# A change to a kernel

A Trainium2 kernel in raw Bass. Each change is traced through the code before it is run; then its result is given, and at the end why.

## The inputs

From the reference program:

~~~python
D_MODEL = 1024
BATCH = 1
SEQ = 256
DEPTH = 2
DEC_BATCH = 1
DEC_SEQ = 64
PAST_LEN = 256
CHUNK = 64
EPS = 1e-6
F32 = jnp.float32
D_RNN = 512
RNN_BLOCKS = 8
RNN_BLOCK = D_RNN // RNN_BLOCKS
CONV_W = 4
LRU_C = 8.0
D_POOL = 512
POOL_WINDOWS = (2, 4, 8, 16)
POOL_GROUPS = 4
POOL_GROUP = D_POOL // POOL_GROUPS
POOL_HIST = 15
N_HEADS = 8
HEAD_DIM = 64
ROT_DIM = HEAD_DIM // 4
ROPE_THETA = 500000.0
D_ATT = N_HEADS * 2 * HEAD_DIM
Q_BLOCK = 128
N_BRANCH = 3
IN_COLS = 2 * D_RNN + D_POOL + 3 * D_ATT + N_BRANCH * D_MODEL
PEER_HEADS = 8
D_KEY = 256
N_KEYS = 128
N_EXPERTS = N_KEYS * N_KEYS
PEER_TOPK = 16
PEER_BLOCK = 256
kernel_name = 'hybrid_rglru_pool_diffattn_peer_stream_step'
~~~

The reference program's inputs, by name, type and shape:

~~~text
x_prompt: float32 [1, 256, 1024]
x_sample: float32 [1, 64, 1024]
cache_k: float32 [2, 1, 256, 8, 2, 64]
cache_v: float32 [2, 1, 256, 8, 128]
state_conv: float32 [2, 1, 3, 512]
state_lru: float32 [2, 1, 512]
state_pool: float32 [2, 1, 15, 512]
norm1_g: float32 [2, 1024]
w_in: float32 [2, 1024, 7680]
conv_w: float32 [2, 4, 512]
conv_b: float32 [2, 512]
lru_wa: float32 [2, 8, 64, 64]
lru_ba: float32 [2, 512]
lru_wx: float32 [2, 8, 64, 64]
lru_bx: float32 [2, 512]
lru_L: float32 [2, 512]
pool_w: float32 [2, 4, 128, 128]
pool_scale: float32 [2, 512]
lam_q1: float32 [2, 64]
lam_k1: float32 [2, 64]
lam_q2: float32 [2, 64]
lam_k2: float32 [2, 64]
subln_g: float32 [2, 128]
proj_a: float32 [2, 512, 1024]
proj_b: float32 [2, 512, 1024]
proj_c: float32 [2, 1024, 1024]
w_out: float32 [2, 1024, 1024]
norm2_g: float32 [2, 1024]
peer_wq: float32 [2, 1024, 2048]
peer_subkeys: float32 [2, 2, 128, 128]
peer_u: float32 [2, 16384, 1024]
peer_v: float32 [2, 16384, 1024]
final_g: float32 [1024]
~~~

## The kernel

This version passes the check below. Parts that the changes do not touch are left out, as marked.

~~~python
from contextlib import ExitStack
import numpy as np
import concourse.bass as bass
from concourse import mybir
F32 = mybir.dt.float32
U32 = mybir.dt.uint32
ALU = mybir.AluOpType
ACT = mybir.ActivationFunctionType
AX_X = mybir.AxisListType.X
P = 128
DEPTH, D_MODEL, SEQ, DEC_SEQ, PAST = 2, 1024, 256, 64, 256
TOK = SEQ + DEC_SEQ
TILES = 3
TOKD = TILES * P
KC = D_MODEL // P
D_RNN = D_POOL = 512
RC = D_RNN // P
CONV_W, POOL_HIST, CHUNK = 4, 15, 64
HEADS, HD = 8, 64
HW = 2 * HD
ROT = HD // 8
N_BRANCH = 3
COL_Q = 2 * D_RNN + D_POOL
COL_G = COL_Q + 3 * HEADS * HW
# ... lines 25 to 28 left out
FAR = -1e30
LOW = -3e38
SCALE = HD ** -0.5
# ... lines 32 to 37 left out
ROW = dict(conv_state=0, pool_state=3, lru_state=18, conv_w=19, conv_b=23, lru_ba=24, lru_bx=25,
# ... lines 39 to 87 left out
class Signal:
    def __init__(self, sem, per_layer, unit=1, start=0):
# ... lines 90 to 100 stand in the diff
    with ctx:
        def sb(name, shape, dt=F32):
            return ctx.enter_context(nc.sbuf_tensor(name, shape, dt))
        started = []
        def signal(name, per_layer, unit=1, start=0):
            s = Signal(ctx.enter_context(nc.semaphore(name)), per_layer, unit, start)
            if start:
                started.append(s)
            return s
        def landing(name, per_layer):
            return signal(name, per_layer, 16)
# ... lines 112 to 114 left out
            def cut(*shape, at=None):
                n = int(np.prod(shape))
                a = used[0] if at is None else at
                assert a + n <= size, (name, a, n)
                used[0] = a + n
                v = t[:, a:a + n]
                names = "abc"[:len(shape)]
                if len(shape) > 1:
                    v = v.rearrange(f"p ({' '.join(names)}) -> p {' '.join(names)}",
                                    **{names[i]: shape[i] for i in range(len(shape))})
                return v
            return cut
        X = sb("X", [P, TILES, D_MODEL])
        HT = sb("HT", [P, KC, TOKD])
# ... lines 129 to 132 left out
        cut = parts("YT_SALL", 16 * TOK)
# ... lines 134 to 139 left out
        cut = parts("WQKV_E", 2 * KC * 3 * HW)
        WQKV = cut(2, KC * 3 * HW)
        WQKV = [WQKV[:, i, :].rearrange("p (c n) -> p c n", c=KC) for i in range(2)]
# ... lines 143 to 149 left out
        cut = parts("MIX_RINGS", 8 * ROW_UV)
# ... lines 151 to 161 left out
        XQ = cut(RC, XQ_W)
# ... lines 163 to 182 stand in the diff
        LAMV = cut(4, HD)
        POOLW = cut(RC, P)
        PT = sb("PT", [P, RC, NROW])
# ... lines 186 to 194 left out
        neg_lam = sb("neg_lam", [P, 1])
        LCON = sb("LCON", [P, 3])
        SUBG = sb("SUBG", [P, 1])
        QS = sb("QS", [P, 2, TOKD])
        ident = sb("ident", [P, P])
# ... lines 200 to 206 stand in the diff
        rstd = sb("rstd", [P, TILES])
# ... lines 208 to 219 stand in the diff
        rec = sb("rec", [P, TILES, 2])
# ... lines 221 to 238 left out
        ps = ctx.enter_context(nc.psum_tensor("ps", [P, 8 * 512], F32))
        def bank(i, a=0, b=512):
            return ps[:, i * 512 + a:i * 512 + b]
        setup = signal("setup", 0)
        loaded_x = landing("loaded_x", 0)
        loaded_t = landing("loaded_t", 0)
        gain_in = landing("gain_in", 2)
# ... lines 246 to 253 stand in the diff
        par_sb = signal("par_sb", 2)
# ... lines 255 to 275 left out
        so_ready = signal("so_ready", 1)
# ... lines 277 to 293 stand in the diff
        pta_ps = signal("pta_ps", HEADS)
        ptb_ps = signal("ptb_ps", HEADS)
        pta_ev = signal("pta_ev", HEADS, start=1)
        ptb_ev = signal("ptb_ev", HEADS, start=1)
        att_done = signal("att_done", HEADS, start=1)
        cache_free = signal("cache_free", HEADS, start=2)
        o_ev = signal("o_ev", HEADS, start=1)
# ... lines 301 to 340 left out
        shifted = signal("shifted", 2)
# ... lines 342 to 347 stand in the diff
            def row(name, n=1):
                return rows[ROW[name]:ROW[name] + n, :]
# ... lines 350 to 381 left out
        def _(sp):
            for t in range(2):
                sp.dma_start(X[:, t, :], x_prompt[0, t * P:(t + 1) * P, :]).then_inc(loaded_x.sem, 16)
            sp.dma_start(X[0:CHUNK, 2, :], x_sample[0]).then_inc(loaded_x.sem, 16)
            sp.dma_start(X[CHUNK:P, 2, :], x_sample[0]).then_inc(loaded_x.sem, 16)
# ... lines 387 to 396 left out
            with sp.Fori(0, DEPTH) as l:
# ... lines 398 to 406 left out
                for dst, src in loads:
                    sp.dma_start(dst, src).then_inc(small_in.sem, 16)
                for u in range(1, 3 * HB):
# ... lines 410 to 428 stand in the diff
                sp.nop(nofuse=True)
                sp.dma_start(G, gains[bass.ds(l * 2 + 1, 1)].rearrange("a d -> (a d)").partition_broadcast(P))\
# ... lines 431 to 436 left out
                def half(i, src):
# ... lines 438 to 443 left out
                sp.wait_ge(*kv_stored.at(l, HEADS))
# ... lines 445 to 451 left out
                def chunk_weights(c):
                    dc = c // 2
                    for i in CHUNK_W[c % 2]:
# ... lines 455 to 459 left out
                        half(i, merge_w[l, i, BLOCK_OF[dc]]).then_inc(half_in[i].sem, 16)
# ... lines 461 to 489 left out
            sp.dma_start(y_sample[0], HN[2][0:DEC_SEQ, :]).then_inc(stored.sem, 16)
            sp.wait_ge(stored.sem, 3 * 16)
        @block.gpsimd
        def _(pool):
            for s in started:
                pool.sem_inc(s.sem, s.start)
            pool.memset(ident[:, :], 0.0).then_inc(setup.sem, 1)
            pool.memset(twins[:, :], 0.0).then_inc(setup.sem, 1)
            pool.memset(rows[:, :], 0.0).then_inc(setup.sem, 1)
# ... lines 499 to 512 left out
            pool.dma_start(ROTT[:, :, :, :], rot_table.rearrange("t p a r -> p t a r"))\
# ... lines 514 to 542 stand in the diff
                t, first = ORDER[n][0], GROUP * STEPS.index((n, 0))
                pool.wait_ge(*idx_ready.at(l, n + 1))
                for j in range(PICKS_T[t]):
                    p = first + j
                    r = SLOT_OF[p]
                    if NTH[p] == 0:
# ... lines 549 to 552 left out
                        if r == 10:
                            pool.wait_ge(*half_used[4].at(l, KC))
# ... lines 555 to 560 left out
                    pool.nop(nofuse=True)
# ... lines 562 to 570 stand in the diff
                                   (lru_prompt[l], ST_LP, 1), (lru_sample[l], ST_LS, 1)):
# ... lines 572 to 579 left out
        def _(pe):
            pe.wait_ge(setup.sem, 13)
            def norm_turn(l, n, tiles):
                for t in tiles:
                    pe.wait_ge(*hn_ready.at(l, n * TILES + t + 1))
                    for a in range(TURNS):
# ... lines 586 to 588 left out
                        for c in range(KC // TURNS):
                            i = pe.transpose(bank(TURN_BANK[n][t] + a, c * P, (c + 1) * P),
# ... lines 591 to 612 stand in the diff
                for c in range(KC):
# ... lines 614 to 713 left out
            def rest_scores(l, h):
                pe.wait_ge(*pq_ev.at(l, PH + h + 1))
                for k in range(2):
                    for t in range(2):
# ... lines 718 to 777 stand in the diff
                t = ORDER[STEPS[s][0]][0]
# ... lines 779 to 794 left out
            with pe.Fori(0, DEPTH) as l:
# ... lines 796 to 818 left out
                for c in range(RC):
                    for j, wt in enumerate((BDA, BDX)):
                        if c >= 1:
                            pe.wait_ge(*sig_ev.at(l, 2 * c - 1 + j))
                        pe.matmul(bank(6 + j, 0, XC_W), wt[:, c, :], XC[:, c, :],
# ... lines 824 to 830 stand in the diff
# ... lines 831 to 841 left out
# ... lines 842 to 852 stand in the diff
                for hh in range(HEADS):
# ... lines 854 to 860 stand in the diff
# ... lines 861 to 926 left out
        def _(act):
# ... lines 928 to 935 left out
            def turned(l, n, tiles):
                for t in tiles:
                    for a in range(TURNS):
                        act.wait_ge(*nt_ps.at(l, (n * TILES + t) * TURNS + a + 1))
# ... lines 940 to 973 stand in the diff
                act.activation(GEX[:, half, :], BSM[:, :], ACT.Exp, accum_out=GSM[:, half:half + 1])\
# ... lines 975 to 987 left out
            with act.Fori(0, DEPTH) as l:
# ... lines 989 to 1004 left out
                act.activation(LE[:, :], LD[:, :], ACT.Exp).then_inc(lam_exp.sem, 1)
# ... lines 1006 to 1008 left out
                act.activation(spt[:, 2, :], spt[:, 1, :], ACT.Ln, bias=1.0).then_inc(sp_ln.sem, 1)
# ... lines 1010 to 1012 left out
                for c in range(RC):
                    for j, (dst, row) in enumerate(((RG, "lru_ba"), (IG, "lru_bx"))):
                        act.wait_ge(*bd_ps.at(l, 2 * c + j + 1))
                        act.activation(dst[:, c, :], bank(6 + j, 0, XC_W), ACT.Sigmoid,
                                       bias=PT[:, c, ROW[row]:ROW[row] + 1]).then_inc(sig_ev.sem, 1)
# ... lines 1018 to 1025 left out
                act.drain().then_inc(decay.sem, 1)
# ... lines 1027 to 1043 stand in the diff
                def gates(u):
# ... lines 1045 to 1050 left out
                for hh in range(HEADS):
                    act.wait_ge(*yt_ps.at(l, hh + 1))
# ... lines 1053 to 1068 left out
                def first_queries(h):
                    act.wait_ge(*pq_ps.at(l, h + 1))
                    act.activation(QS[:, :, 0:P], two(bank(7, 0, 2 * P)), ACT.Copy).then_inc(pq_ev.sem, 1)
# ... lines 1072 to 1147 left out
        def _(dve):
            dve.wait_ge(setup.sem, 13)
            dve.wait_ge(loaded_x.sem, 4 * 16)
            def fence():
                dve.drain()
            def normed(l, n, t):
                dve.wait_ge(*sq_done.at(l, n * TILES + t + 1))
                dve.reciprocal(rstd[:, t:t + 1], sd[:, t:t + 1])
                fence()
# ... lines 1157 to 1205 stand in the diff
                dve.tensor_copy(STG, lists(t, h))
# ... lines 1207 to 1342 left out
            with dve.Fori(0, DEPTH) as l:
# ... lines 1344 to 1440 left out
                dve.tensor_copy(SO[:, :, ST_LS:ST_LS + 1], RG[:, :, XC_W - 1:XC_W])
# ... lines 1442 to 1453 stand in the diff
                dve.reciprocal(sso[:, :, :], rso[:, :, :])
# ... lines 1455 to 1459 left out
                for u in range(GB):
# ... lines 1461 to 1469 left out
                    dve.tensor_tensor(M0[:, u * UNIT:(u + 1) * UNIT], sg[0], sg[2], ALU.add).then_inc(m0_ev.sem, 1)
                for n in range(GB):
                    dve.wait_ge(*xa_ps.at(l, n + 1))
                    x = X[:, 0, n * UNIT:(n + 1) * UNIT]
                    dve.tensor_tensor(x, x, bank(n, 0, UNIT), ALU.add).then_inc(xa_ev.sem, 1)
# ... lines 1475 to 1520 left out
                normed(l + 1, 0, 2)
# ... lines 1522 to 1528 stand in the diff
_OUTS = [(1, 256, 1024), (1, 64, 1024),
         (2, 1, 256, 8, 2, 64), (2, 1, 256, 8, 128), (2, 1, 3, 512), (2, 1, 512), (2, 1, 15, 512),
         (2, 1, 64, 8, 2, 64), (2, 1, 64, 8, 128), (2, 1, 3, 512), (2, 1, 512), (2, 1, 15, 512)]
def constants():
# ... lines 1533 to 1539 stand in the diff
    lam = [0.8 - 0.6 * np.exp(-0.3 * l) for l in range(DEPTH)]
    lc = np.array([[x, 1.0 - x, l * N_EXPERTS] for l, x in enumerate(lam)], np.float32)
    return {"rot_table": rot, "pool_inv": pool_inv, "layer_consts": lc}
def kernel(**inputs):
# ... lines 1544 to 1549 left out
    rows = {"peer_uv": _np.concatenate([inputs["peer_u"], inputs["peer_v"]], axis=-1)}
# ... lines 1551 to 1555 left out
    rows["gains"] = _np.concatenate([*(inputs[n][l:l + 1] for l in range(DEPTH) for n in ("norm1_g", "norm2_g")),
                                     inputs["final_g"].reshape(1, D_MODEL)])
# ... lines 1558 to 1563 stand in the diff
        args.append(nc.dram_tensor(f"in_{name}_dram", a.shape, _mybir.dt.from_np(a.dtype), kind="ExternalInput").ap())
    for i, shape in enumerate(_OUTS):
# ... lines 1566 to 1569 left out
~~~

## The check

Each version is built for the chip and then run in the instruction-level simulator with its race detector on. The run must end, and the outputs must be finite and agree with the reference within bounds. A version can fail by a data race, a semaphore race, a deadlock, NaN or inf, wrong values, a read of memory that it has not written, or a refusal by the build. The simulator fills memory that was never written with NaN and refuses most reads of bytes that still belong to an earlier tile. The race detector takes semaphore waits and drains, with what follows from them, as order. Queue order serves between TensorE's matmuls and transposes, except in the row-tile case below; on another engine it does not order a compute instruction's write after an earlier compute instruction's read, whatever the distance. It also counts as data races, when nothing orders them, two engines on one PSUM bank and 32-partition quadrant, reads included; two matmuls from different row tiles of one tiling mode into one bank and quadrant; and two Pool instructions in which different Q7 cores both read or both write the same 16 partitions, the cores being counted from each operand's start partition. A wait on an engine's compute instruction covers its earlier compute instructions. Most reads of SBUF or PSUM bytes last written under another tensor's name are refused, padding included.

## Change 1, to the kernel above

~~~diff
--- before.py
+++ after.py
@@ -90,11 +90,12 @@
         self.sem, self.per_layer, self.unit, self.start = sem, per_layer, unit, start
     def at(self, l, n):
         return self.sem, (l * self.per_layer + n) * self.unit + self.start
-def build(nc, x_prompt, x_sample, cache_k, cache_v, state_conv, state_lru, state_pool,
+def build(nc, x_prompt, x_sample, cache_v, state_conv, state_lru, state_pool,
           w_in, conv_w, conv_b, lru_wa, lru_ba, lru_wx, lru_bx, lru_L,
           pool_w, pool_scale, lam_q1, lam_k1, lam_q2, lam_k2, subln_g,
           peer_subkeys,
           rot_table, pool_inv, layer_consts, peer_uv, gains, merge_w, out_w, query_w,
+          qkv_w, past_k,
           y_prompt, y_sample, k_prompt, v_prompt, conv_prompt, lru_prompt, pool_prompt,
           k_sample, v_sample, conv_sample, lru_sample, pool_sample):
     ctx = ExitStack()
@@ -163,20 +164,21 @@
         S1 = cut(RC, XQ_W)
         S2 = cut(RC, XQ_W)
         OALL = cut(TILES, HEADS, HW)
-        ZH = cut(2, TILES * 3 * HW)
-        ZH = [ZH[:, i, :].rearrange("p (t n) -> p t n", t=TILES) for i in range(2)]
+        ZH = cut(2, 2, 3 * HW)
+        ZH = [ZH[:, i] for i in range(2)]
+        ZS = cut(2, 3 * HW)
         SUMS = [(S1, S2)[c % 2][:, c, :] for c in range(RC)]
         POOL_PARTS = ((POOL_HIST, SEQ, 0), (XQ_S + POOL_HIST, DEC_SEQ, SEQ))
         MT = cut(KC, 2 * P, at=0)
         SGA = cut(2, N_BRANCH, UNIT, at=3 * ROW_UV)
         M0 = cut(D_MODEL, at=4 * ROW_UV)
         MT0 = cut(KC, P)
-        QT = cut(2, TOKD, at=0)
-        KT = cut(2 * PAST + P)
+        QT = cut(TOKD, at=0)
+        KT = cut(TOKD)
         PR = [cut(2, P), cut(2, 2 * P), cut(2, PAST + DEC_SEQ)]
         PC = [cut(P), cut(2 * P), cut(3 * P)]
         PTA = cut(3 * P)
-        PTB = cut(3 * P)
+        PTB = cut(3 * CHUNK)
         SQ = cut(TILES, HW)
         rows = cut(D_RNN, at=10672)
         SKR = cut(2, NK)
@@ -200,7 +202,7 @@
         twins = sb("twins", [P, P])
         eps_c = sb("eps_c", [P, 1])
         iota16 = sb("iota16", [P, TOPK])
-        ROTT = sb("ROTT", [P, TILES, 2, ROT])
+        ROTT = sb("ROTT", [P, TILES, 2, 2 * ROT])
         PINV = sb("PINV", [P, 4, TOK])
         ss = sb("ss", [P, TILES])
         sd = sb("sd", [P, TILES])
@@ -208,12 +210,12 @@
         sso = sb("sso", [P, TILES, HEADS])
         rso = sb("rso", [P, TILES, HEADS])
         CKV = GC[:, D_MODEL:ROW_UV].rearrange("p (i a t e) -> p i a t e", i=2, a=2, t=2)
-        CK = [CKV[:, i, 0] for i in range(2)]
+        CK = [CKV[:, i, 0].rearrange("p t e -> p (t e)") for i in range(2)]
         CV = [CKV[:, i, 1] for i in range(2)]
         DG = GC[:, D_MODEL:D_MODEL + N_DG * CHUNK].rearrange("p (n c) -> p n c", n=N_DG)
         SG = sb("SG", [P, N_BRANCH, REST])
         HOT = sb("HOT", [P, 2, TOPK * TOPK])
-        rot_a = sb("rot_a", [P, 4, TILES, 4, ROT])
+        rot_a = sb("rot_a", [P, 2, 2, 4, 2 * ROT])
         mxs = sb("mxs", [P, TILES, 2])
         nb = sb("nb", [P, TILES, 2])
         sme = sb("sme", [P, TILES, 2])
@@ -246,8 +248,7 @@
         gain_used = signal("gain_used", 2)
         w_in_slot = [landing(f"w_in_slot{i}", SLOT_USES[i]) for i in range(SLOTS)]
         w_used = [signal(f"w_used{i}", SLOT_USES[i], start=1) for i in range(SLOTS)]
-        qkv_in = [landing(f"qkv_in{i}", 3 * HEADS // 2) for i in range(2)]
-        qkv_used = [signal(f"qkv_used{i}", HEADS // 2, start=1) for i in range(2)]
+        qkv_in = [landing(f"qkv_in{i}", HEADS // 2) for i in range(2)]
         cache_in = [landing(f"cache_in{i}", 2 * HEADS // 2) for i in range(2)]
         layer_done = signal("layer_done", 4, start=1)
         par_ps = signal("par_ps", 2)
@@ -277,17 +278,17 @@
         so_ps = signal("so_ps", 1)
         so_sb = signal("so_sb", 1)
         so_out = landing("so_out", 6)
-        z_ps = signal("z_ps", TILES * HEADS)
-        z_ev = signal("z_ev", TILES * HEADS)
-        rot_mul = signal("rot_mul", 4 * HEADS)
-        rot_done = signal("rot_done", 2 * HEADS, start=1)
-        kv_out = [landing(f"kv_out{i}", 4 * HEADS // 2) for i in range(2)]
+        z_ps = signal("z_ps", 6 * HEADS // 2)
+        z_ev = signal("z_ev", 5 * HEADS // 2)
+        rot_mul = signal("rot_mul", 2 * 3 * HEADS // 2)
+        rot_done = signal("rot_done", 2 * 3 * HEADS // 2)
+        kv_out = [landing(f"kv_out{i}", (6, 2)[i] * HEADS // 2) for i in range(2)]
         kv_stored = signal("kv_stored", HEADS, start=1)
         qt_ps = signal("qt_ps", HEADS)
-        qt_ev = signal("qt_ev", 2 * HEADS)
+        qt_ev = signal("qt_ev", HEADS)
         kt_ps = signal("kt_ps", HEADS)
         kt_ev = signal("kt_ev", HEADS)
-        s_ps = signal("s_ps", TILES * HEADS)
+        s_ps = signal("s_ps", 2 * TILES * HEADS)
         nb_ready = signal("nb_ready", TILES * HEADS)
         ex_done = signal("ex_done", 2 * TILES * HEADS, start=1)
         p_ready = signal("p_ready", TILES * HEADS)
@@ -342,6 +343,14 @@
         acc_clear = signal("acc_clear", TILES)
         y_ready = signal("y_ready", 0)
         stored = landing("stored", 0)
+        def turn(h, t):
+            return 5 * (h // 2) + (t if t == 2 else t + 3 * (h % 2))
+        def products(h, t):
+            n = turn(h, t)
+            return n + 1 + (n + 3) // 5
+        def scores(t, m):
+            a = ps[:, ((3, 7), (4, 6), (5, 2))[t][m] * 512:][:, 0:(P, 2 * P, PAST + DEC_SEQ)[t]]
+            return a if t < 2 else a[0:DEC_SEQ]
         def bcast(row):
             return row.partition_broadcast(P)
         def small_loads(l):
@@ -410,19 +419,18 @@
                     ff_unit(u)
                 sp.wait_ge(*nt_ev.at(l, TILES * TURNS))
                 sp.nop(nofuse=True)
-                with sp.Fori(0, HEADS // 2) as g:
+                for g in range(HEADS // 2):
                     for par in range(2):
                         h = g * 2 + par
-                        sp.wait_ge(*qkv_used[par].at(l, g))
-                        for part in range(3):
-                            col = COL_Q + part * HEADS * HW + h * HW
-                            sp.dma_start(
-                                WQKV[par][:, :, part * HW:(part + 1) * HW],
-                                w_in[l, :, bass.ds(col, HW)].rearrange("(c p) n -> p c n", p=P))\
-                                .then_inc(qkv_in[par].sem, 16)
+                        if g:
+                            sp.wait_ge(*z_ps.at(l, products(h - 2, 1 if par else 2)))
+                            sp.nop(nofuse=True)
+                        sp.dma_start(WQKV[par].rearrange("p c n -> p (c n)"), qkv_w[l, h]).then_inc(qkv_in[par].sem, 16)
+                    for par in range(2):
+                        h = g * 2 + par
                         sp.wait_ge(*cache_free.at(l, h - 1))
-                        sp.dma_start(CK[par], cache_k[l, 0, :, h].rearrange("(t p) m d -> p t (m d)", p=P))\
-                            .then_inc(cache_in[par].sem, 16)
+                        sp.nop(nofuse=True)
+                        sp.dma_start(CK[par], past_k[l, h]).then_inc(cache_in[par].sem, 16)
                         sp.dma_start(CV[par], cache_v[l, 0, :, h].rearrange("(t p) e -> p t e", p=P))\
                             .then_inc(cache_in[par].sem, 16)
                 sp.wait_ge(*gain_used.at(l, 1))
@@ -514,29 +522,46 @@
                 .then_inc(loaded_t.sem, 16)
             pool.dma_start(PINV[:, :, :], pool_inv.partition_broadcast(P)).then_inc(loaded_t.sem, 16)
             pool.wait_ge(loaded_t.sem, 2 * 16)
-            def rotary(l, h_before, par):
-                h = h_before * 2 + par
-                z = ZH[par][:, :, 0:2 * HW].rearrange("p t (m d) -> p t m d", m=4)
-                x1, x2 = z[:, :, :, 0:ROT], z[:, :, :, ROT:2 * ROT]
-                cos = ROTT[:, :, 0, :].unsqueeze(2).to_broadcast([P, TILES, 4, ROT])
-                sin = ROTT[:, :, 1, :].unsqueeze(2).to_broadcast([P, TILES, 4, ROT])
-                pool.wait_ge(*z_ev.at(l, h * TILES + TILES))
-                pool.wait_ge(*rot_done.at(l, h * 2))
-                for n, (a, b) in enumerate(((x1, cos), (x2, sin), (x2, cos), (x1, sin))):
-                    pool.tensor_tensor(rot_a[:, n], a, b, ALU.mult).then_inc(rot_mul.sem, 1)
-                pool.wait_ge(*rot_mul.at(l, h * 4 + 4))
-                pool.tensor_tensor(x1, rot_a[:, 0], rot_a[:, 1], ALU.subtract).then_inc(rot_done.sem, 1)
-                pool.tensor_tensor(x2, rot_a[:, 2], rot_a[:, 3], ALU.add).then_inc(rot_done.sem, 1)
-                pool.wait_ge(*rot_done.at(l, h * 2 + 2))
+            def rotate(l, n, z, table):
+                tiles = z.shape[1]
+                z = z[:, :, 0:2 * HW].rearrange("p t (m d) -> p t m d", m=4)
+                a = [rot_a[:, i, 0:tiles] for i in range(2)]
+                if n:
+                    pool.wait_ge(*rot_done.at(l, 2 * n))
+                    pool.nop(nofuse=True)
+                for i in range(2):
+                    factor = table[:, :, i, :].unsqueeze(2).to_broadcast([P, tiles, 4, 2 * ROT])
+                    pool.tensor_tensor(a[i], z[:, :, :, 0:2 * ROT], factor, ALU.mult).then_inc(rot_mul.sem, 1)
+                pool.wait_ge(*rot_mul.at(l, 2 * n + 2))
+                pool.nop(nofuse=True)
+                pool.tensor_tensor(z[:, :, :, 0:ROT], a[0][:, :, :, 0:ROT], a[1][:, :, :, ROT:2 * ROT], ALU.subtract)\
+                    .then_inc(rot_done.sem, 1)
+                pool.tensor_tensor(z[:, :, :, ROT:2 * ROT], a[0][:, :, :, ROT:2 * ROT], a[1][:, :, :, 0:ROT], ALU.add)\
+                    .then_inc(rot_done.sem, 1)
+            def rotary(l, h):
+                g, par = divmod(h, 2)
                 kcol, vcol = slice(HW, 2 * HW), slice(2 * HW, 3 * HW)
+                pool.wait_ge(*z_ev.at(l, turn(h, 1) + 1))
+                pool.nop(nofuse=True)
+                rotate(l, 3 * g + 2 * par, ZH[par], ROTT[:, 0:2])
+                if par == 0:
+                    pool.wait_ge(*z_ev.at(l, turn(h, 2) + 1))
+                    pool.nop(nofuse=True)
+                    rotate(l, 3 * g + 1, ZS[:, g % 2:g % 2 + 1, :], ROTT[:, 2:3])
+                pool.wait_ge(*rot_done.at(l, 2 * (3 * g + 2 * par) + (2 if par else 4)))
+                pool.nop(nofuse=True)
                 pool.dma_start(k_prompt[l, 0, :, h].rearrange("(t p) m d -> p t (m d)", p=P),
-                               ZH[par][:, 0:2, kcol]).then_inc(kv_out[par].sem, 16)
+                               ZH[par][:, :, kcol]).then_inc(kv_out[par].sem, 16)
                 pool.dma_start(v_prompt[l, 0, :, h].rearrange("(t p) e -> p t e", p=P),
-                               ZH[par][:, 0:2, vcol]).then_inc(kv_out[par].sem, 16)
-                pool.dma_start(k_sample[l, 0, :, h].rearrange("p m d -> p (m d)"),
-                               ZH[par][0:DEC_SEQ, 2, kcol]).then_inc(kv_out[par].sem, 16)
-                pool.dma_start(v_sample[l, 0, :, h], ZH[par][0:DEC_SEQ, 2, vcol]).then_inc(kv_out[par].sem, 16)
-                pool.wait_ge(*kv_out[par].at(l, h_before * 4 + 4))
+                               ZH[par][:, :, vcol]).then_inc(kv_out[par].sem, 16)
+                if par == 0:
+                    for i in range(2):
+                        r = slice(i * DEC_SEQ, (i + 1) * DEC_SEQ)
+                        pool.dma_start(k_sample[l, 0, :, h + i].rearrange("p m d -> p (m d)"), ZS[r, g % 2, kcol])\
+                            .then_inc(kv_out[par].sem, 16)
+                        pool.dma_start(v_sample[l, 0, :, h + i], ZS[r, g % 2, vcol]).then_inc(kv_out[par].sem, 16)
+                pool.wait_ge(*kv_out[par].at(l, (6, 2)[par] * (g + 1)))
+                pool.nop(nofuse=True)
                 pool.sem_inc(kv_stored.sem, 1)
             table = peer_uv.rearrange("l e d -> (l e) d")
             def gathers(l, n):
@@ -562,9 +587,8 @@
                     pool.indirect_dma_start(UV[r], None, table, bass.IndirectOffsetOnAxis(IDX[:, n % 2, j:j + 1], 0))\
                         .then_inc(uv_in[r].sem, 16)
             with pool.Fori(0, DEPTH) as l:
-                with pool.Fori(0, HEADS // 2) as g:
-                    for par in range(2):
-                        rotary(l, g, par)
+                for h in range(HEADS):
+                    rotary(l, h)
                 pool.wait_ge(*so_sb.at(l, 1))
                 for dst, at, n in ((conv_prompt[l, 0], ST_CP, CONV_HIST), (pool_prompt[l, 0], ST_PP, POOL_HIST),
                                    (conv_sample[l, 0], ST_CS, CONV_HIST), (pool_sample[l, 0], ST_PS, POOL_HIST),
@@ -591,22 +615,30 @@
                                              HN[t][:, (a * KC // TURNS + c) * P:(a * KC // TURNS + c + 1) * P],
                                              ident[:, :])
                         i.then_inc(nt_ps.sem, 1)
-            def qkv(l, h, par, tiles):
-                for t in tiles:
-                    if t == 0:
-                        pe.wait_ge(*qkv_in[par].at(l, (h - par) // 2 * 3 + 3) if isinstance(h, int)
-                                   else (qkv_in[par].sem, (l * (3 * HEADS // 2) + (h[0] * 3 + 3)) * 16))
-                    n = None
-                    hh = h if isinstance(h, int) else h[0] * 2 + h[1]
-                    b = (par * TILES + t) % 2
-                    if not (isinstance(h, int) and h == 0 and t < 2):
-                        pe.wait_ge(*z_ev.at(l, hh * TILES + (t - 1)))
-                    for c in range(KC):
-                        i = pe.matmul(bank(b, 0, 3 * HW), HT[:, c, t * P:(t + 1) * P], WQKV[par][:, c, :],
+            def qkv(l, h, t, cs=range(KC)):
+                n, par = turn(h, t), h % 2
+                if cs[0] == 0:
+                    pe.wait_ge(*qkv_in[par].at(l, h // 2 + 1))
+                    if t == 2:
+                        pe.nop(nofuse=True)
+                        pe.wait_ge(*qkv_in[1].at(l, h // 2 + 1))
+                    if n >= 2:
+                        pe.nop(nofuse=True)
+                        pe.wait_ge(*z_ev.at(l, n - 1))
+                    pe.nop(nofuse=True)
+                for c in cs:
+                    if t < 2:
+                        i = pe.matmul(bank(n % 2, 0, 3 * HW), HT[:, c, t * P:(t + 1) * P], WQKV[par][:, c, :],
                                       start=c == 0, stop=c == KC - 1)
-                    i.then_inc(z_ps.sem, 1)
-                    if t == TILES - 1:
-                        pe.drain().then_inc(qkv_used[par].sem, 1)
+                        if c == KC - 1:
+                            i.then_inc(z_ps.sem, 1)
+                    else:
+                        for k in range(2):
+                            i = pe.matmul(bank(n % 2, 0, 3 * HW)[k * CHUNK:(k + 1) * CHUNK],
+                                          HT[:, c, SEQ:SEQ + DEC_SEQ], WQKV[k][:, c, :],
+                                          start=c == 0, stop=c == KC - 1, skip_group_check=True)
+                            if c == KC - 1:
+                                i.then_inc(z_ps.sem, 1)
             def gate(l, u, b):
                 pe.wait_ge(*sga_ev.at(l, u * N_BRANCH + (b + 1 - N_BRANCH)))
                 pe.wait_ge(*w_in_slot[b].at(l, FF_USES[b] + u + 1))
@@ -718,60 +750,92 @@
                         i = pe.matmul(bank(5 + 2 * (h % 2), (2 * k + t) * P, (2 * k + t + 1) * P),
                                       QS[:, k, t * P:(t + 1) * P], SKT[:, k, :], start=True, stop=True)
                 i.then_inc(sc_ps.sem, 1)
-            def head(l, g, par, nxt):
-                h = g * 2 + par
+            def head(l, h):
+                g, par = divmod(h, 2)
                 z = ZH[par]
-                pe.wait_ge(*rot_done.at(l, h * 2 + 2))
+                zs = ZS[:, g % 2, :]
+                half = slice(par * DEC_SEQ, (par + 1) * DEC_SEQ)
+                pe.wait_ge(*rot_done.at(l, 2 * (3 * g + 2 * par + 1)))
+                pe.nop(nofuse=True)
                 pe.wait_ge(*ex_done.at(l, h * 2 * TILES))
-                for t in range(TILES):
+                pe.nop(nofuse=True)
+                for t in range(2):
                     i = pe.transpose(bank(2, t * P, (t + 1) * P), z[:, t, 0:HW], ident[:, :])
-                i.then_inc(qt_ps.sem, 1)
+                if par:
+                    i.then_inc(qt_ps.sem, 1)
                 pe.wait_ge(*pta_ev.at(l, h))
-                for t in range(TILES):
-                    pe.transpose(bank(3, t * P, (t + 1) * P), z[:, t, HW:2 * HW], ident[:, :])
-                pe.wait_ge(cache_in[par].sem, (l * HEADS + (g * 2 + 2)) * 16)
+                pe.nop(nofuse=True)
                 for t in range(2):
-                    i = pe.transpose(bank(5, t * P, (t + 1) * P), CK[par][:, t, :], ident[:, :])
-                i.then_inc(kt_ps.sem, 1)
-                if nxt:
-                    qkv(l, nxt, 1 - par, [0])
-                pe.wait_ge(*qt_ev.at(l, h * 2 + 2))
+                    i = pe.transpose(bank(3, t * P, (t + 1) * P), z[:, t, HW:2 * HW], ident[:, :])
+                if par:
+                    i.then_inc(kt_ps.sem, 1)
+                else:
+                    pe.wait_ge(*rot_done.at(l, 2 * (3 * g + 2)))
+                    pe.nop(nofuse=True)
+                    pe.transpose(bank(2, 2 * P, 3 * P), zs[:, 0:HW], ident[:, :]).then_inc(qt_ps.sem, 1)
+                    pe.transpose(bank(3, 2 * P, 3 * P), zs[:, HW:2 * HW], ident[:, :]).then_inc(kt_ps.sem, 1)
+                if h + 1 < HEADS:
+                    qkv(l, h + 1, 0, range(KC // 2))
+                pe.wait_ge(*qt_ev.at(l, h + 1))
+                pe.nop(nofuse=True)
                 pe.wait_ge(*kt_ev.at(l, h + 1))
+                pe.nop(nofuse=True)
                 pe.wait_ge(*ptb_ev.at(l, h))
+                pe.nop(nofuse=True)
+                pe.wait_ge(*o_ev.at(l, h))
+                pe.nop(nofuse=True)
+                d = [slice(m * HD, (m + 1) * HD) for m in range(2)]
                 for t in range(2):
-                    n = (t + 1) * P
                     for m in range(2):
-                        out = bank(4 if t == 0 else 6, m * n, (m + 1) * n)
-                        i = pe.matmul(out, QT[:, m, t * P:(t + 1) * P], KT[:, 0:n], start=True, stop=True)
-                    i.then_inc(s_ps.sem, 1)
-                for m in range(2):
-                    i = pe.matmul(bank(5 if m == 0 else 2, 0, PAST + DEC_SEQ), QT[:, m, 2 * P:3 * P],
-                                  KT[:, SEQ:SEQ + PAST + DEC_SEQ], start=True, stop=True)
-                i.then_inc(s_ps.sem, 1)
-                if nxt:
-                    qkv(l, nxt, 1 - par, [1, 2])
+                        pe.matmul(scores(t, m), QT[d[m], t * P:(t + 1) * P], KT[d[m], 0:(t + 1) * P],
+                                  start=True, stop=True, skip_group_check=True).then_inc(s_ps.sem, 1)
+                pe.wait_ge(*cache_in[par].at(l, 2 * g + 2))
+                pe.nop(nofuse=True)
+                for past in (1, 0):
+                    for m in range(2):
+                        i = pe.matmul(scores(2, m)[:, slice(0, PAST) if past else slice(PAST, PAST + DEC_SEQ)],
+                                      QT[d[m], SEQ + par * DEC_SEQ:SEQ + (par + 1) * DEC_SEQ],
+                                      CK[par][d[m], :] if past else
+                                      KT[d[m], SEQ + par * DEC_SEQ:SEQ + (par + 1) * DEC_SEQ],
+                                      start=True, stop=True, skip_group_check=True)
+                        if not past:
+                            i.then_inc(s_ps.sem, 1)
+                if h + 1 < HEADS:
+                    qkv(l, h + 1, 0, range(KC // 2, KC))
+                    qkv(l, h + 1, 1)
+                    if par:
+                        qkv(l, h + 1, 2)
                 else:
                     gate(l, 0, 0)
                 for t in range(2):
                     pe.wait_ge(*p_ready.at(l, h * TILES + t + 1))
+                    pe.nop(nofuse=True)
                     for c in range(t + 1):
                         i = pe.transpose(bank(3, (t + c) * P, (t + c + 1) * P), PC[t][:, c * P:(c + 1) * P],
                                          ident[:, :])
                 i.then_inc(pta_ps.sem, 1)
                 pe.wait_ge(*p_ready.at(l, h * TILES + 3))
+                pe.nop(nofuse=True)
+                own, past = (2, (0, 1)) if par == 0 else (0, (1, 2))
                 for c in range(3):
-                    i = pe.transpose(bank(4, c * P, (c + 1) * P), PC[2][:, c * P:(c + 1) * P], ident[:, :])
+                    i = pe.transpose(bank(4, c * CHUNK, (c + 1) * CHUNK), PC[2][0:DEC_SEQ, c * P:(c + 1) * P],
+                                     ident[0:DEC_SEQ, 0:DEC_SEQ])
                 i.then_inc(ptb_ps.sem, 1)
-                pe.wait_ge(*o_ev.at(l, h))
                 pe.wait_ge(*pta_ev.at(l, h + 1))
-                v = [z[:, t, 2 * HW:3 * HW] for t in range(TILES)]
+                pe.nop(nofuse=True)
+                v = [z[:, t, 2 * HW:3 * HW] for t in range(2)]
                 pe.matmul(bank(7, 0, P), PTA[:, 0:P], v[0], start=True, stop=True)
                 pe.matmul(bank(7, P, 2 * P), PTA[:, P:2 * P], v[0], start=True, stop=False)
                 pe.matmul(bank(7, P, 2 * P), PTA[:, 2 * P:3 * P], v[1], start=False, stop=True)
                 pe.wait_ge(*ptb_ev.at(l, h + 1))
-                for c, vv in enumerate((CV[par][:, 0, :], CV[par][:, 1, :], v[2])):
-                    i = pe.matmul(bank(7, 2 * P, 3 * P), PTB[:, c * P:(c + 1) * P], vv,
-                                  start=c == 0, stop=c == 2)
+                pe.nop(nofuse=True)
+                for n, c in enumerate((own, *past)):
+                    w = PTB[:, c * CHUNK:(c + 1) * CHUNK]
+                    to = bank(7, 2 * P, 3 * P)[0:DEC_SEQ]
+                    if n == 0:
+                        pe.matmul(to, w[half], zs[half, 2 * HW:3 * HW], start=True, stop=False, skip_group_check=True)
+                    else:
+                        i = pe.matmul(to, w, CV[par][:, n - 1, :], start=False, stop=n == 2, skip_group_check=True)
                 i.then_inc(att_done.sem, 1)
                 pe.drain().then_inc(cache_free.sem, 1)
             def experts(l, s):
@@ -824,7 +888,8 @@
                                   start=True, stop=True).then_inc(bd_ps.sem, 1)
                 ff(5)
                 pe.wait_ge(*par_sb.at(l, 2))
-                qkv(l, 0, 0, range(TILES))
+                for t in range(TILES):
+                    qkv(l, 0, t)
                 pe.wait_ge(*d_ready.at(l, 1))
                 pe.wait_ge(*ff_ev.at(l, 12))
                 for c in range(RC):
@@ -842,11 +907,8 @@
                 pe.wait_ge(*pl_ev.at(l, RC))
                 pe.wait_ge(*so_sb.at(l, 1))
                 pe.nop(nofuse=True)
-                with pe.Fori(0, HEADS // 2 - 1) as g:
-                    head(l, g, 0, (g, 1))
-                    head(l, g, 1, (g + 1, 0))
-                head(l, HEADS // 2 - 1, 0, (HEADS // 2 - 1, 1))
-                head(l, HEADS // 2 - 1, 1, None)
+                for h in range(HEADS):
+                    head(l, h)
                 gate(l, 0, 1)
                 gate(l, 0, 2)
                 pe.wait_ge(*on_ready.at(l, 1))
@@ -854,7 +916,8 @@
                     if hh >= 2:
                         pe.wait_ge(*yt_ev.at(l, hh - 1))
                     for t in range(TILES):
-                        i = pe.transpose(bank(6 + hh % 2, t * P, (t + 1) * P), OALL[:, t, hh, :], ident[:, :])
+                        n = P if t < 2 else DEC_SEQ
+                        i = pe.transpose(bank(6 + hh % 2, t * P, t * P + n), OALL[0:n, t, hh, :], ident[0:n, 0:n])
                     i.then_inc(yt_ps.sem, 1)
                 pe.wait_ge(*yt_ev.at(l, HEADS))
                 pe.nop(nofuse=True)
@@ -940,34 +1003,37 @@
                         act.activation(HT[:, a * KC // TURNS:(a + 1) * KC // TURNS, t * P:(t + 1) * P],
                                        bank(TURN_BANK[n][t] + a).rearrange("p (c k) -> p c k", k=P), ACT.Copy)\
                             .then_inc(nt_ev.sem, 1)
-            def z_out(l, g, par, tiles):
-                h = g * 2 + par
-                for t in tiles:
-                    if t == 0 and not (isinstance(g, int) and g == 0):
-                        act.wait_ge(*att_done.at(l, g * 2 + (par - 1)))
-                        act.wait_ge(*kv_stored.at(l, g * 2 + (par - 1)))
-                    act.wait_ge(*z_ps.at(l, h * TILES + t + 1))
-                    act.activation(ZH[par][:, t, :], bank((par * TILES + t) % 2, 0, 3 * HW), ACT.Copy)\
-                        .then_inc(z_ev.sem, 1)
-            def head(l, g, par, nxt):
-                h = g * 2 + par
+            def z_out(l, h, t):
+                g, par = divmod(h, 2)
+                if t == 0 and h >= 2:
+                    act.wait_ge(*att_done.at(l, h - 1))
+                    act.nop(nofuse=True)
+                    act.wait_ge(*kv_stored.at(l, h - 1))
+                    act.nop(nofuse=True)
+                act.wait_ge(*z_ps.at(l, products(h, t)))
+                act.nop(nofuse=True)
+                act.activation(ZH[par][:, t, :] if t < 2 else ZS[:, g % 2, :], bank(turn(h, t) % 2, 0, 3 * HW), ACT.Copy)\
+                    .then_inc(z_ev.sem, 1)
+            def head(l, h):
+                g, par = divmod(h, 2)
                 act.wait_ge(*qt_ps.at(l, h + 1))
-                for m in range(2):
-                    d = slice(m * HD, (m + 1) * HD)
-                    act.activation(QT[d, m, :], bank(2, 0, TOKD)[d], ACT.Copy).then_inc(qt_ev.sem, 1)
-                if nxt is not None:
-                    z_out(l, *nxt, [0])
+                act.nop(nofuse=True)
+                n = SEQ if par else TOKD
+                act.activation(QT[:, 0:n], bank(2, 0, n), ACT.Copy).then_inc(qt_ev.sem, 1)
                 for t in range(TILES):
                     act.wait_ge(*nb_ready.at(l, h * TILES + t + 1))
-                    n = P * (t + 1) if t < 2 else PAST + DEC_SEQ
+                    act.nop(nofuse=True)
+                    r = P if t < 2 else DEC_SEQ
                     for m in range(2):
-                        src = (bank(4, m * n, (m + 1) * n), bank(6, m * n, (m + 1) * n),
-                               bank(5 if m == 0 else 2, 0, n))[t]
-                        act.activation(PR[t][:, m, :], src, ACT.Exp, bias=nb[:, t, m:m + 1], scale=SCALE,
-                                       accum_out=sme[:, t, m:m + 1]).then_inc(ex_done.sem, 1)
-                if nxt is not None:
-                    z_out(l, *nxt, [1, 2])
+                        act.activation(PR[t][0:r, m, :], scores(t, m), ACT.Exp, bias=nb[0:r, t, m:m + 1], scale=SCALE,
+                                       accum_out=sme[0:r, t, m:m + 1]).then_inc(ex_done.sem, 1)
+                if h + 1 < HEADS:
+                    z_out(l, h + 1, 0)
+                    z_out(l, h + 1, 1)
+                    if par:
+                        z_out(l, h + 1, 2)
                 act.wait_ge(*pta_ps.at(l, h + 1))
+                act.nop(nofuse=True)
                 act.activation(PTA, bank(3, 0, 3 * P), ACT.Copy).then_inc(pta_ev.sem, 1)
             def exponents(l, unit, half):
                 act.wait_ge(*best_ready.at(l, unit + 1))
@@ -1027,17 +1093,15 @@
                 ff(5)
                 act.wait_ge(*oma.at(l, 1))
                 act.activation(RG[:, :, :], RG[:, :, :], ACT.Sqrt).then_inc(root.sem, 1)
-                z_out(l, 0, 0, range(TILES))
+                for t in range(TILES):
+                    z_out(l, 0, t)
                 for c in range(RC):
                     act.wait_ge(*pl_ps.at(l, c + 1))
                     act.activation(YT[:, RC + c, :], bank(4 + c % 2, 0, TOK), ACT.Copy,
                                    scale=PT[:, c, ROW["pool_scale"]:ROW["pool_scale"] + 1])\
                         .then_inc(pl_ev.sem, 1)
-                with act.Fori(0, HEADS // 2 - 1) as g:
-                    head(l, g, 0, (g, 1))
-                    head(l, g, 1, (g + 1, 0))
-                head(l, HEADS // 2 - 1, 0, (HEADS // 2 - 1, 1))
-                head(l, HEADS // 2 - 1, 1, None)
+                for h in range(HEADS):
+                    head(l, h)
                 act.wait_ge(*sso_ready.at(l, 1))
                 act.activation(rso[:, :, :], sso[:, :, :], ACT.Sqrt, bias=eps_c[:, :], scale=1.0 / HW)\
                     .then_inc(sso_root.sem, 1)
@@ -1157,49 +1221,57 @@
                 dve.wait_ge(*gain_in.at(l, n + 1))
                 dve.scalar_tensor_tensor(out=HN[t], in0=X[:, t, :], scalar=rstd[:, t:t + 1],
                                          in1=G, op0=ALU.mult, op1=ALU.mult).then_inc(hn_ready.sem, 1)
-            def head(l, g, par):
-                h = g * 2 + par
+            def head(l, h):
+                par = h % 2
                 dve.wait_ge(*kt_ps.at(l, h + 1))
-                dve.tensor_copy(KT[:, 0:SEQ], bank(3, 0, SEQ))
-                dve.tensor_copy(KT[:, 2 * SEQ:2 * SEQ + P], bank(3, SEQ, SEQ + P))
-                dve.tensor_copy(KT[:, SEQ:2 * SEQ], bank(5, 0, PAST))
-                dve.drain().then_inc(kt_ev.sem, 1)
+                dve.nop(nofuse=True)
+                n = SEQ if par else TOKD
+                dve.tensor_copy(KT[:, 0:n], bank(3, 0, n)).then_inc(kt_ev.sem, 1)
                 for t in range(TILES):
-                    dve.wait_ge(*s_ps.at(l, h * TILES + t + 1))
+                    dve.wait_ge(*s_ps.at(l, (h * TILES + t + 1) * 2))
+                    dve.nop(nofuse=True)
+                    r = P if t < 2 else DEC_SEQ
                     if t < 2:
                         n = P * (t + 1)
-                        maps = bank(4 if t == 0 else 6, 0, 2 * n).rearrange("p (m k) -> p m k", m=2)
-                        dve.memset(maps[0:CHUNK, :, n - CHUNK:n], FAR)
+                        for m in range(2):
+                            dve.memset(scores(t, m)[0:CHUNK, n - CHUNK:n], FAR)
                         fence()
-                        dve.tensor_reduce(mxs[:, t, :], maps, AX_X, ALU.max)
-                    else:
-                        for m in range(2):
-                            dve.tensor_reduce(mxs[:, t, m:m + 1], bank(5 if m == 0 else 2, 0, PAST + DEC_SEQ),
-                                              AX_X, ALU.max)
+                    for m in range(2):
+                        dve.tensor_reduce(mxs[0:r, t, m:m + 1], scores(t, m), AX_X, ALU.max)
                     fence()
-                    dve.tensor_scalar(nb[:, t, :], mxs[:, t, :], -SCALE, None, ALU.mult)\
+                    dve.tensor_scalar(nb[0:r, t, :], mxs[0:r, t, :], -SCALE, None, ALU.mult)\
                         .then_inc(nb_ready.sem, 1)
                 for t in range(TILES):
+                    r = P if t < 2 else DEC_SEQ
                     n = P * (t + 1) if t < 2 else PAST + DEC_SEQ
                     dve.wait_ge(*ex_done.at(l, h * 2 * TILES + 2 * t + 2))
-                    dve.reciprocal(rec[:, t, :], sme[:, t, :])
+                    dve.nop(nofuse=True)
+                    dve.reciprocal(rec[0:r, t, :], sme[0:r, t, :])
                     fence()
-                    dve.tensor_tensor(rec[:, t, 1:2], rec[:, t, 1:2], neg_lam[:, :], ALU.mult)
-                    dve.tensor_scalar(PC[t][:, 0:n], PR[t][:, 0, :], rec[:, t, 0:1], None, ALU.mult)
+                    dve.tensor_tensor(rec[0:r, t, 1:2], rec[0:r, t, 1:2], neg_lam[0:r, :], ALU.mult)
+                    if t < 2 or par == 0:
+                        spans = [(PC[t][0:r, 0:n], 0, n)]
+                    else:
+                        spans = [(PC[2][0:r, P:P + PAST], 0, PAST), (PC[2][0:r, DEC_SEQ:P], PAST, n)]
+                    for to, a, b in spans:
+                        dve.tensor_scalar(to, PR[t][0:r, 0, a:b], rec[0:r, t, 0:1], None, ALU.mult)
                     fence()
-                    dve.scalar_tensor_tensor(out=PC[t][:, 0:n], in0=PR[t][:, 1, :], scalar=rec[:, t, 1:2],
-                                             in1=PC[t][:, 0:n], op0=ALU.mult, op1=ALU.add)
+                    for to, a, b in spans:
+                        dve.scalar_tensor_tensor(out=to, in0=PR[t][0:r, 1, a:b], scalar=rec[0:r, t, 1:2],
+                                                 in1=to, op0=ALU.mult, op1=ALU.add)
                     dve.drain().then_inc(p_ready.sem, 1)
                 dve.wait_ge(*ptb_ps.at(l, h + 1))
-                dve.tensor_copy(PTB[:, :], bank(4, 0, 3 * P)).then_inc(ptb_ev.sem, 1)
+                dve.nop(nofuse=True)
+                dve.tensor_copy(PTB[:, :], bank(4, 0, 3 * CHUNK)).then_inc(ptb_ev.sem, 1)
                 dve.wait_ge(*att_done.at(l, h + 1))
-                dve.tensor_copy(OALL[:, :, h, :], bank(7, 0, 3 * P).rearrange("p (t e) -> p t e", t=TILES))\
-                    .then_inc(o_ev.sem, 1)
-                fence()
-                o = OALL[:, :, bass.ds(h, 1), :].rearrange("p t a e -> p t (a e)")
+                dve.nop(nofuse=True)
+                dve.tensor_copy(OALL[:, 0:2, h, :], bank(7, 0, 2 * P).rearrange("p (t e) -> p t e", t=2))
+                dve.tensor_copy(OALL[0:DEC_SEQ, 2, h, :], bank(7, 2 * P, 3 * P)[0:DEC_SEQ])
+                dve.drain().then_inc(o_ev.sem, 1)
+                o = OALL[:, :, h, :]
                 dve.tensor_tensor(SQ, o, o, ALU.mult)
                 fence()
-                dve.tensor_reduce(sso[:, :, bass.ds(h, 1)].rearrange("p t a -> p (t a)"), SQ, AX_X, ALU.add)
+                dve.tensor_reduce(sso[:, :, h], SQ, AX_X, ALU.add)
             def lists(t, h):
                 return SALL0[:, 2 * h:2 * h + 2, :] if t == 0 else SALL12[:, t - 1, 2 * h:2 * h + 2, :]
             def best_keys(t, h):
@@ -1442,12 +1514,10 @@
                 dve.drain().then_inc(so_ready.sem, 1)
                 dve.wait_ge(*so_ps.at(l, 1))
                 dve.tensor_copy(SOT[:, :], bank(6)).then_inc(so_sb.sem, 1)
-                dve.memset(PC[2][:, PAST + DEC_SEQ:3 * P], 0.0)
-                dve.memset(QT[HD:P, 0, :], 0.0)
-                dve.memset(QT[0:HD, 1, :], 0.0)
-                with dve.Fori(0, HEADS // 2) as g:
-                    for par in range(2):
-                        head(l, g, par)
+                dve.memset(PC[2][0:DEC_SEQ, PAST + DEC_SEQ:3 * P], 0.0)
+                dve.memset(OALL[DEC_SEQ:P, 2], 0.0)
+                for h in range(HEADS):
+                    head(l, h)
                 fence()
                 dve.drain().then_inc(sso_ready.sem, 1)
                 dve.wait_ge(*sso_root.at(l, 1))
@@ -1522,7 +1592,7 @@
                 dve.drain().then_inc(gain_used.sem, 1)
                 dve.wait_ge(*layer_done.at(l, 4))
             dve.drain().then_inc(y_ready.sem, 1)
-_INS = ['x_prompt', 'x_sample', 'cache_k', 'cache_v', 'state_conv', 'state_lru', 'state_pool',
+_INS = ['x_prompt', 'x_sample', 'cache_v', 'state_conv', 'state_lru', 'state_pool',
         'w_in', 'conv_w', 'conv_b', 'lru_wa', 'lru_ba', 'lru_wx', 'lru_bx', 'lru_L',
         'pool_w', 'pool_scale', 'lam_q1', 'lam_k1', 'lam_q2', 'lam_k2', 'subln_g',
         'peer_subkeys']
@@ -1533,7 +1603,8 @@
     pos = np.concatenate([np.arange(SEQ), PAST + np.arange(DEC_SEQ), PAST + np.arange(DEC_SEQ)])
     inv = np.float32(500000.0) ** (-np.arange(ROT, dtype=np.float32) / np.float32(ROT))
     ang = pos.astype(np.float32)[:, None] * inv.astype(np.float32)[None, :]
-    rot = np.stack([np.cos(ang), np.sin(ang)], axis=1).astype(np.float32).reshape(TILES, P, 2, ROT)
+    rot = np.stack([np.cos(ang), np.sin(ang)], axis=1).astype(np.float32).reshape(TILES, P, 2, 1, ROT)
+    rot = np.concatenate([rot, rot], axis=3).reshape(TILES, P, 2, 2 * ROT)
     t = np.concatenate([np.arange(SEQ), PAST + np.arange(DEC_SEQ)])
     counts = np.stack([np.minimum(t + 1, w) for w in (2, 4, 8, 16)])
     pool_inv = (1.0 / counts).astype(np.float32)
@@ -1558,6 +1629,9 @@
     rows["merge_w"] = _np.stack([blocks(w) for w in (*gates, proj_ab, inputs["proj_c"])], axis=1)
     rows["out_w"] = blocks(inputs["w_out"])
     rows["query_w"] = blocks(inputs["peer_wq"])
+    w = inputs["w_in"][:, :, COL_Q:COL_G].reshape(DEPTH, KC, P, 3, HEADS, HW)
+    rows["qkv_w"] = w.transpose(0, 4, 2, 1, 3, 5).reshape(DEPTH, HEADS, P, KC * 3 * HW)
+    rows["past_k"] = inputs["cache_k"][:, 0].transpose(0, 2, 3, 4, 1).reshape(DEPTH, HEADS, HW, PAST)
     for name, a in [(n, inputs[n]) for n in _INS] + list(constants().items()) + list(rows.items()):
         a = _np.ascontiguousarray(a)
         arrays[f"in_{name}_dram"] = a
~~~

### Trace

1. The hunks in order.
   - Signature: `cache_k` out; `qkv_w`, `past_k` in.
   - MIX_RINGS: `ZH` 2x2x384, new `ZS` 2x384, `QT` and `KT` 384 columns, `PTB` 192.
   - `ROTT` and `rot_a` reshaped; `CK` flattened.
   - Semaphores: `qkv_used` removed; `z_ps` 24, `z_ev` 20, `rot_mul` and `rot_done` 24, `s_ps` 48, `qt_ev` 8, `kv_out` 24 and 8 per layer.
   - New helpers `turn`, `products`, `scores`.
   - SP: qkv and cache loads unrolled.
   - Pool: `rotate`, `rotary`.
   - PE: `qkv`, `head`, OALL transposes. ACT: `z_out`, `head`. DVE: `head`, memsets.
   - Host: `_INS`, rotation table, `qkv_w`, `past_k`.

2. Space. `ZH`+`ZS` is 1536+768 = 2304 floats, equal to the old 2·3·384. The area at 0 gives QT 384, KT 768, PR 2176, PC 2944, PTA 3328, PTB 3520, SQ 3904, shorter than before. `ROTT` grows by 48 floats and `rot_a` shrinks by 128. No growth.

3. Counting. `turn` gives 0,1,2 for head 0, 3,4 for head 1, 5,6,7 for head 2. `products` gives 1,2,4,5,6,7,8,10. PE issues turns in that order, because `t == 2` runs only for an even head and increments twice. The last is turn 19: 20+22//5 = 24. All agree with the per-layer constants.

4. WQKV reuse without `qkv_used`. For h=2 SP waits `z_ps` 4, after both k products of turn 2; for h=3 it waits 6, after head 1's second tile. WQKV[1] is also read by turn 2, which 6 covers. For h=7 the wait is products(5,1): turn 14, 15+3 = 18, the last use of head 5's weights. At g=0 of layer 1 there is no such wait, but `nt_ev.at(l, TILES * TURNS)` follows PE transposes issued after all of layer 0's matmuls, and a wait on an engine's compute instruction covers its earlier compute instructions. Closed.

5. Could SP block PE? Head 1 needs `qkv_in[1]` at 2 for `qkv(2, 2)`. SP reaches that load after z_ps 6, produced in head 0; its cache waits before it need only `cache_free` 1 and 2, the start value. Head 3 needs g=2 loads; SP first needs `cache_free.at(l, 2)`, head 1 complete, then z_ps 10 and 12, from heads 1 and 2. The last trip is alike. No cycle.

6. PSUM banks 0 and 1. Turn n waits `z_ev` n-1, so turn n-2 in the same bank is evacuated. `qkv(h+1, 2)` needs turn(h+1,0) out; ACT does this after its exps, whose scores PE has already issued. ACT's `kv_stored.at(l, h)` needs Pool's head h-1, whose z_ev counts came earlier. The t=2 matmuls write partitions 0-63 and 64-127: the zero region is per bank and quadrant, so the two open groups do not clear each other's bits, as the Trainium skill's PSUM page states.

7. Rotation. a0 = x·cos and a1 = x·sin over 16 elements; `a0[0:8]-a1[8:16]` and `a0[8:16]+a1[0:8]` are the old formula. Rotation numbers 3g, 3g+1, 3g+2 match the waits. Rewriting `rot_a` waits `rot_done` 2n; at n=0 of layer 1 the previous layer's final wait, 2·11+2 = 24, covers all. The host repeats cos and sin over 16, and tile 2 holds the 64 sample positions twice. Each Pool operand starts at partition 0.

8. ZS and ZH lifetimes. `ZS[:, g%2]` is rewritten two pairs later; for h=4, `att_done.at(l,3)` and `kv_stored.at(l,3)` show heads 0-2 finished, covering heads 0 and 1. `z_out(1,0)` has lost its waits. In layer 0 nothing used ZH[1]; in layer 1 Pool waited all `kv_out` before its gathers, and the expert phase closes on those. Some links of that chain are left out.

9. Scores. m=0 contracts partitions 0-63, m=1 64-127: different row tiles. Do they meet in a bank? `((3, 7), (4, 6), (5, 2))` keeps m=0 in 3,4,5 and m=1 in 7,6,2, so no. Bank 3 is free by `kt_ev`, 2 by `qt_ev`, 4 by `ptb_ev`, 7 by `o_ev` (now before the scores), 5 and 6 by `ex_done`. `s_ps` gives 2, 4, 6 per head against DVE's `(h * TILES + t + 1) * 2`. Within t=2 the second start=True clears bits, not the finished past columns.

10. Operand contents. `past_k` has rows (m d) and columns PAST, matching `CK[par][d[m], :]`. QT/KT columns 256-383 hold sample tokens of both heads; the odd head copies only 256 and reads 320-383, written in the even head. PE reads these before the next even head overwrites them, which follows `qt_ps`.

11. PC[2]. Even head: past in 0-255, own in 256-319, zeros in 320-383. Chunk 2 with `w[half]` rows 0-63 is own, chunks 0 and 1 past. Odd head: own in 64-127, past in 128-383; chunk 0 rows 64-127 pair with `zs[64:128]`; chunks 1 and 2 meet CV 0 and 1. Columns 0-63 are then finite leftovers, never used. The next even head finds stale finite values in 320-383, likewise unused.

12. The attention accumulation in bank 7: own matmul with K=64, on rows 64-127 for odd heads, then K=128 matmuls into the same cells. Is that a row-tile clash? The check names different row tiles of one tiling mode; K=128 spans all rows and is another mode. This is the least certain reading, though no line contradicts it.

13. DVE and OALL. `OALL[DEC_SEQ:P, 2]` is zeroed before SQ reads all rows; both copies are drained before `o` is read. PC[2]'s memset lies at 2880-2943, inside RG, and follows a drain. `mxs`, `nb`, `sme`, `rec` are read only on the rows written. OALL transposes take 64 rows and produce 64 columns, 320 in total; the evacuation line is left out.

14. Host. The slice COL_Q:COL_G is 3072 = 3·8·128, and the transpose gives (L,H,P,KC,3,HW) as WQKV expects. Rows are appended in signature order. Cache DMA counts remain two per head and `kv_out` 6 and 2 per pair.

15. Weighing. No fault was found. The riskiest new access is the odd head's K=64 matmul on rows 64-127 in bank 7, beside K=128 matmuls; differing tiling modes and PE queue order close it, while the score pairs are closed by `((3, 7), (4, 6), (5, 2))`. The forecast is that the version passes.

Verdict before the run: it passes the check (chance of passing: 80 in 100).

### Result

The version passed the check. It also gave the right result on a Trainium2 chip.

## Why change 1 passed

A near version deadlocked:

~~~text
DeadlockException: Deadlock detected!
simulate(): machine quiescent with 5 timeline(s) still parked — deadlock:
  Core 0: PE waits for SP, SP waits for PE.
  The program has branches, so an instruction said to be still to come may never run.
  Core 0: PE is stuck at I-4042 (EventSemaphore, just before kernel.py:632): qkv_in0 (Sem115) is 16 and must be >= 32. SP I-188 (DMACopy, kernel.py:429) adds 16 on each pass of its loop, and SP is stuck in that loop at I-225; 3 more instructions would add to it.
[cut]
~~~

From that version to this one:

~~~diff
--- before.py
+++ after.py
@@ -250,5 +250,4 @@
         w_used = [signal(f"w_used{i}", SLOT_USES[i], start=1) for i in range(SLOTS)]
         qkv_in = [landing(f"qkv_in{i}", HEADS // 2) for i in range(2)]
-        qkv_used = [signal(f"qkv_used{i}", HEADS // 2, start=1) for i in range(2)]
         cache_in = [landing(f"cache_in{i}", 2 * HEADS // 2) for i in range(2)]
         layer_done = signal("layer_done", 4, start=1)
@@ -425,5 +424,5 @@
                         h = g * 2 + par
                         if g:
-                            sp.wait_ge(*z_ps.at(l, products(h - par, 2) if par == 0 else products(h - 2, 1)))
+                            sp.wait_ge(*z_ps.at(l, products(h - 2, 1 if par else 2)))
                             sp.nop(nofuse=True)
                         sp.dma_start(WQKV[par].rearrange("p c n -> p (c n)"), qkv_w[l, h]).then_inc(qkv_in[par].sem, 16)
~~~

The removed `qkv_used` semaphore protected WQKV[par] from being overwritten by the next load. Its replacement must name a product already issued without that load. For h=2, `products(h - 2, 1 if par else 2)` is products(0, 2): turn 2, so 2+1+5//5 = 4, PE's last read of WQKV[0] for heads 0 and 1. For h=3 it is products(1, 1): turn 4, so 4+1+7//5 = 6. Both values come from turns whose weights were loaded in the g=0 trip, so SP can proceed.

The near version used `products(h - par, 2) if par == 0`. For h=2 that is products(2, 2): turn 7, so 7+1+10//5 = 10. Turns 5 to 7 read the very weights SP has yet to load, so z_ps stops at 6.

PE's first wait for turn 5, `pe.wait_ge(*qkv_in[par].at(l, h // 2 + 1))`, needs 2·16 = 32. The message reports exactly that: qkv_in0 is 16 and must be >= 32, PE waits for SP and SP waits for PE. SP's I-225 is likely the z_ps wait for h=2, as the message does not name its operand. The rule comes from the code and the message: a load that fills a buffer must wait for the consumers of its earlier contents, and must not wait on work that needs the load itself.

The trace in hindsight. The forecast was right. Steps 3 to 5 decided it: the counts 1,2,4,5,6,7,8,10, the waits 4 and 6 for heads 2 and 3, and 18 for head 7 all recount correctly, and step 5 asked directly whether SP could block PE. 

Some closings rest on unprinted lines. Step 13 places PC[2]'s memset "inside RG", but the cuts before `XQ` are left out. Step 8 admits missing links for ZH across layers. Step 4's "after all of layer 0's matmuls" also needs left-out code.

The result settles step 12's doubt for this kernel: the K=64 matmul beside K=128 ones in bank 7 passed the checker, and the chip gave the right result.

To carry over. When a dedicated buffer-free semaphore is replaced by a count of products, compute the awaited count for the first reuse and confirm that every product up to it uses weights already loaded, while still covering the last read of the old contents.
